# A change to a kernel

A Trainium2 kernel in raw Bass. Each change is traced through the code before it is run; then its result is given, and at the end why.

## The inputs

From the reference program:

~~~python
D_MODEL = 1024
BATCH = 1
SEQ = 512
DEPTH = 1
MIX_WIDTH = D_MODEL
FOURIER_WIDTH = MIX_WIDTH // 2
N_FOURIER_GROUPS = 4
FOURIER_GROUP = FOURIER_WIDTH // N_FOURIER_GROUPS
N_DIFF_HEADS = 4
DIFF_V_DIM = (MIX_WIDTH - FOURIER_WIDTH) // N_DIFF_HEADS
DIFF_QK_DIM = DIFF_V_DIM // 2
Q_WIDTH = N_DIFF_HEADS * 2 * DIFF_QK_DIM
V_WIDTH = N_DIFF_HEADS * DIFF_V_DIM
IN_COLS = FOURIER_WIDTH + 2 * Q_WIDTH + V_WIDTH
Q_BLOCK = 128
N_BUCKETS = 32
MAX_DISTANCE = 128
N_EXPERTS = 32
TOP_K = 4
D_FF = D_MODEL
SWIGLU_ALPHA = 1.702
SWIGLU_LIMIT = 7.0
MOE_BLOCK = 128
EPS = 1e-6
kernel_name = "hybrid_fourier_diffattn_moe_block"
_drawn_inputs = setup_inputs
def setup_inputs(seed: int = 0) -> dict:
    key = jax.random.key(seed)
    ks = jax.random.split(key, 24)
    f32 = jnp.float32
    L, D = DEPTH, D_MODEL
    nrm = lambda k, shape, s: jax.random.normal(k, shape, f32) * s
    return {
        "x": nrm(ks[0], (BATCH, SEQ, D), 1.0),
        "c": nrm(ks[1], (BATCH, D), 1.0),
        "w_ada": nrm(ks[2], (L, D, 6 * D), D ** -0.5),
        "b_ada": nrm(ks[3], (L, 6 * D), 0.1),
        "g_mix": 1.0 + nrm(ks[4], (L, D), 0.05),
        "w_in": nrm(ks[5], (L, D, IN_COLS), D ** -0.5),
        "w_fourier": nrm(ks[6], (L, N_FOURIER_GROUPS, FOURIER_GROUP, FOURIER_GROUP), FOURIER_GROUP ** -0.5),
        "q_norm_g": 1.0 + nrm(ks[7], (L, DIFF_QK_DIM), 0.05),
        "k_norm_g": 1.0 + nrm(ks[8], (L, DIFF_QK_DIM), 0.05),
        "lambda_q1": nrm(ks[9], (L, DIFF_QK_DIM), 0.1),
        "lambda_k1": nrm(ks[10], (L, DIFF_QK_DIM), 0.1),
        "lambda_q2": nrm(ks[11], (L, DIFF_QK_DIM), 0.1),
        "lambda_k2": nrm(ks[12], (L, DIFF_QK_DIM), 0.1),
        "g_subln": 1.0 + nrm(ks[13], (L, DIFF_V_DIM), 0.05),
        "w_out": nrm(ks[14], (L, MIX_WIDTH, D), MIX_WIDTH ** -0.5),
        "rel_bias": nrm(ks[15], (N_BUCKETS, N_DIFF_HEADS), 0.5),
        "g_ffn": 1.0 + nrm(ks[16], (L, D), 0.05),
        "w_router": nrm(ks[17], (L, D, N_EXPERTS), D ** -0.5),
        "b_router": nrm(ks[18], (L, N_EXPERTS), 0.01),
        "w1": nrm(ks[19], (L, N_EXPERTS, D, 2 * D_FF), D ** -0.5),
        "b1": nrm(ks[20], (L, N_EXPERTS, 2 * D_FF), 0.02),
        "w2": nrm(ks[21], (L, N_EXPERTS, D_FF, D), D_FF ** -0.5),
        "b2": nrm(ks[22], (L, N_EXPERTS, D), 0.02),
    }
def setup_inputs(seed=0):
    import zlib
    import numpy as np
    out = dict(_drawn_inputs(seed))
    spreads = {}
    factors = {'q_norm_g': 4.398,
     'k_norm_g': 4.345,
     'lambda_q1': 24.9,
     'lambda_k1': 31.008,
     'lambda_k2': 33.04,
     'b_router': 3.31,
     'b1': 6.949,
     'b2': 8.0,
     'lambda_q2': 8.0}
    for name, (base, spread) in spreads.items():
        noise = np.random.default_rng([zlib.crc32(name.encode()), seed]).standard_normal(out[name].shape)
        drawn = base * np.exp(spread * noise) if base else spread * noise
        out[name] = __import__('jax').numpy.asarray(drawn.astype(out[name].dtype))
    for name, factor in factors.items():
        out[name] = (out[name] * factor).astype(out[name].dtype)
    return out
~~~

## The kernel

This version passes the check below. Parts that the changes do not touch are left out, as marked.

~~~python
import math
import numpy as np
import concourse.bass as bass
from concourse import mybir
from contextlib import ExitStack
F32 = mybir.dt.float32
BF16 = mybir.dt.bfloat16
I32 = mybir.dt.int32
U32 = mybir.dt.uint32
ALU = mybir.AluOpType
ACT = mybir.ActivationFunctionType
AX = mybir.AxisListType
P = 128
D = 1024
S = 512
KD = D // P
NT = S // P
HEADS = 4
GROUPS = 4
DQK = 64
DV = 128
COLS = 2048
NBUCKET = 32
REL = 2 * S - 1
TW = S + (NT - 1) * P
NE = 32
TOPK = 4
SLOTS = 64
HALF = D // 2
MAXBLK = 64
NA = S * TOPK
EPS = 1e-6
LAM_INIT = 0.8 - 0.6 * math.exp(-0.3 * 0)
LIMIT = 7.0
ALPHA = 1.702
C_ID, C_ONE, C_UP, C_BLK = 0, 128, 256, 384
C_IOTA, C_THR, C_UEX, C_UIN, C_BI = 512, 544, 552, 648, 744
C_END = C_BI + MAXBLK + 1
SMALL_RING = 2048
def bass_encoder_block(nc, A, out):
    x_v = A["x"].rearrange("b (t p) d -> p (b t) d", p=P)
# ... lines 42 to 48 left out
    x1_dram = nc.dram_tensor("x1_dram", (S, D), F32).ap()
    h2_dram = nc.dram_tensor("h2_dram", (2 * S, HALF), F32).ap()
    y_dram = nc.dram_tensor("y_dram", (2 * NA, HALF), F32).ap()
    slot_dram = nc.dram_tensor("slot_dram", (SLOTS * MAXBLK, 1), I32).ap()
    bias_dram = nc.dram_tensor("bias_dram", (HEADS, REL + 1), F32).ap()
    skew_dram = nc.dram_tensor("skew_dram", (P, HEADS, REL + 1), F32).ap()
    ctx = ExitStack()
    with ctx:
        def sb(name, shape, dt=F32):
            return ctx.enter_context(nc.sbuf_tensor(name, shape, dt))
        def sem(name):
            return ctx.enter_context(nc.semaphore(name))
        WA = sb("WA", [P, 24576])
        WB = sb("WB", [P, 24576])
        WORK = sb("WORK", [P, 6144])
        cst = sb("cst", [P, C_END])
        cint = sb("cint", [P, 20], I32)
        mod = sb("mod", [P, 48])
        prm = sb("prm", [P, 64])
        vec = sb("vec", [P, 56])
        pcol = sb("pcol", [P, 15])
        brow = sb("brow", [1, NE])
# ... lines 71 to 73 left out
        gate = sb("gate", [P, NT, TOPK])
        gdense = sb("gdense", [P, NT, NE])
        table = sb("table", [1, NE + 1], I32)
        gcur = sb("gcur", [P, 1], I32)
        scur = sb("scur", [P, 1], I32)
        bank = [ctx.enter_context(nc.psum_tensor(f"bank{i}", [P, 512], F32)) for i in range(8)]
        ident = cst[:, C_ID:C_ID + P]
        ones = cst[:, C_ONE:C_ONE + P]
        upper = cst[:, C_UP:C_UP + P]
        blocks64 = cst[:, C_BLK:C_BLK + P]
        def k3(ap, n):
            return ap.rearrange("p (a n) -> p a n", n=n)
# ... lines 86 to 101 left out
        wr = k3(WB[:, 12032:12288], NE)
        xn2 = k3(WB[:, 4096:8192], D)
        mixT = k3(WB[:, 12288:16384], S)
        w_out = k3(WB[:, 16384:24576], D)
        h2T = k3(WB[:, 16384:20480], S)
        ebuf = [k3(b, S) for b in (WORK[:, 0:1024], WORK[:, 1024:2048], WB[:, 23552:24576])]
        aT = WORK[:, 2048:6144].rearrange("p (b k n) -> p b k n", b=2, k=NT)
        wf = WB[:, 13824:14336]
# ... lines 110 to 119 left out
        lgt = k3(WORK[:, rt0:rt0 + 128], NE)
        top = k3(WORK[:, rt0 + 128:rt0 + 160], 8)
        topi = k3(WORK[:, rt0 + 160:rt0 + 192], 8).bitcast(U32)
        topf = k3(WORK[:, rt0 + 192:rt0 + 208], TOPK)
        member = k3(WORK[:, rt0 + 208:rt0 + 336], NE)
        place = k3(WORK[:, rt0 + 336:rt0 + 464], NE)
        dest = WORK[:, rt0 + 464:rt0 + 480]
        desti = WORK[:, rt0 + 480:rt0 + 496].bitcast(I32)
        destr = WORK[:, rt0 + 496:rt0 + 512].bitcast(I32)
        onehot = WORK[:, rt0 + 512:rt0 + 1024].rearrange("p (t k e) -> p t k e", t=NT, k=TOPK)
        picked = WORK[:, rt0 + 1024:rt0 + 1536].rearrange("p (t k e) -> p t k e", t=NT, k=TOPK)
        empty = WORK[:, 1024:1056].bitcast(I32)
        slots = WORK[:, 1056:1056 + MAXBLK].bitcast(I32)
        slotq = WORK[:, 1120:1120 + MAXBLK].bitcast(I32)
        blkt = WORK[0:96, 1184:1184 + MAXBLK + 1]
        cntc = WORK[0:NE, 1250:1251]
        nbt = WORK[0:NE, 1252:1259]
        nbc = WORK[0:NE, 1260:1261]
        nbw = WORK[0:NE, 1264:1264 + P]
        expr = WORK[:, 1392:1424]
# ... lines 140 to 176 left out
        in_small = sem("in_small")
# ... lines 178 to 183 left out
        in_dft = sem("in_dft")
        in_wout = sem("in_wout")
        in_b1 = sem("in_b1")
        in_slots = sem("in_slots")
        in_w = [[sem(f"in_w{b}_{j}") for j in range(8)] for b in range(2)]
        bias_out = sem("bias_out")
        skew_out = sem("skew_out")
        empty_out = sem("empty_out")
        x1_out = sem("x1_out")
        h2_out = sem("h2_out")
        slot_out = sem("slot_out")
        out_done = [sem(f"out_done{i}") for i in range(2)]
        prm_tr = sem("prm_tr")
        bias_mm = sem("bias_mm")
# ... lines 198 to 206 left out
        pv_mm = sem("pv_mm")
        oss_mm = sem("oss_mm")
# ... lines 209 to 211 left out
        out_mm = sem("out_mm")
        h2_tr = sem("h2_tr")
        logit_mm = sem("logit_mm")
        rank_mm = sem("rank_mm")
        first_mm = sem("first_mm")
        x_tr = sem("x_tr")
        up_mm = [sem(f"up_mm{i}") for i in range(2)]
        act_tr = sem("act_tr")
        down_half = sem("down_half")
# ... lines 221 to 224 left out
        v_chain = sem("v_chain")
# ... lines 226 to 240 left out
        x1_ok = sem("x1_ok")
        h2_ok = sem("h2_ok")
        h2T_v = sem("h2T_v")
        lgt_ok = sem("lgt_ok")
        dif_ok = sem("dif_ok")
        member_ok = sem("member_ok")
        nb_ok = sem("nb_ok")
        table_ok = sem("table_ok")
        dest_ok = sem("dest_ok")
        idx_ok = sem("idx_ok")
        glu_ok = sem("glu_ok")
        lin_ok = sem("lin_ok")
        act_ok = sem("act_ok")
# ... lines 254 to 276 left out
        h2T_a = sem("h2T_a")
        gexp_ok = sem("gexp_ok")
        sig_ok = sem("sig_ok")
        xT_ok = sem("xT_ok")
        actT_ok = sem("actT_ok")
        grow_ok = sem("grow_ok")
        p_chain = sem("p_chain")
        empty_ok = sem("empty_ok")
        b1_ok = sem("b1_ok")
        gcur_ok = sem("gcur_ok")
        gfirst_ok = sem("gfirst_ok")
        gathered = sem("gathered")
        scattered = sem("scattered")
# ... lines 290 to 296 left out
        PAIRS = NE // 2
        NSMALL = 6
        @block.sync
        def _(sp):
# ... lines 301 to 303 left out
            def load_ada(pair):
                for i in range(2):
                    sp.dma_start(wada[i], wada_v[:, :, (2 * pair + i) * D:(2 * pair + i + 1) * D]).then_inc(in_ada[i], 16)
# ... lines 307 to 325 left out
            def load_w1(e, b, n):
                sp.dma_start(w1b[b][:, 8 * n:8 * n + 8, :], w1_v[:, e, :, 512 * n:512 * n + 512])\
                    .then_inc(in_w[b][(n % 2) * 2 + n // 2], 16)
            def load_w2(e, b, part, half):
                k0 = half * 4 + part * 2
                sp.dma_start(w2b[b][:, k0:k0 + 2, :], w2_v[:, e, k0:k0 + 2, :])\
                    .then_inc(in_w[b][4 + part * 2 + half], 16)
# ... lines 333 to 337 left out
            sp.wait_ge(row_mm, 3)
            sp.dma_start(wr, wr_v).then_inc(in_wr, 16)
            sp.wait_ge(prob_tr, 16)
            sp.dma_start(w_out[:, KD - 1:KD, :], wout_v[:, KD - 1:KD, :]).then_inc(in_wout, 16)
            sp.wait_ge(pv_mm, HEADS)
            for r in range(3):
                sp.dma_start(b1raw[32 * r:32 * r + 32, :], A["b1"].rearrange("l e n -> (l e) n")).then_inc(in_b1, 16)
            sp.wait_ge(mixo_ok, HEADS)
            for part in range(2):
                for half in range(2):
                    load_w2(0, 0, part, half)
            for t in range(NT):
                sp.wait_ge(x1_ok, t + 1)
                sp.dma_start(x1_dram.rearrange("(t p) d -> p t d", p=P)[:, t, :], x[:, t, :]).then_inc(x1_out, 16)
                sp.wait_ge(h2_ok, t + 1)
                sp.dma_start(h2_dram.rearrange("(t p h) d -> p t (h d)", p=P, h=2)[:, t, :], xn2[:, t, :]).then_inc(h2_out, 16)
            sp.wait_ge(x1_out, 16 * NT)
            sp.wait_ge(h2_out, 16 * NT)
            sp.wait_ge(logit_mm, 1)
            for n in (0, 2, 1, 3):
                load_w1(1, 1, n)
            for part in range(2):
                for half in range(2):
                    load_w2(1, 1, part, half)
            sp.wait_ge(slot_out, 16 * NT * TOPK)
            for half in range(2):
                sp.dma_start(slots[64 * half:64 * half + 64, :], slot_dram.rearrange("(s b) o -> s (b o)", b=MAXBLK))\
                    .then_inc(in_slots, 16)
            sp.wait_ge(table_ok, 1)
            with sp.Fori(1, PAIRS) as i:
                for b in range(2):
                    last = sp.value_load(table[0:1, bass.ds(2 * i - 1 + b, 1)], min_val=1, max_val=MAXBLK)
                    e = 2 * i + b
                    def underway(j):
                        if j >= 3:
                            sp.wait_ge(in_w[b][j - 3], 16 * (i + 1))
                        else:
                            sp.wait_ge(in_w[1 - b][j + 5], 16 * (i + b))
                    sp.wait_ge(table_ok, 1)
                    for j, (used, n) in enumerate(((up_mm[0], 0), (up_mm[0], 2), (up_mm[1], 1), (up_mm[1], 3))):
                        sp.wait_ge(used, last)
# ... lines 379 to 398 left out
        def _(pe):
# ... lines 400 to 482 left out
            def modulation_row(r):
                pe.wait_ge(diag_ok, r + 1)
                if r >= 1:
                    pe.wait_ge(row_ok, r)
                for c in range(2):
                    last = pe.matmul(bank[6 + c][:, :], ones, diag[:, c * 512:(c + 1) * 512], start=True, stop=True)
                last.then_inc(row_mm, 1)
# ... lines 490 to 492 left out
            for n in range(16 + 6):
# ... lines 494 to 516 left out
                if n >= 6 and n % 4 == 2 and n <= 18:
# ... lines 518 to 523 left out
                    for k in range(NT):
                        last = pe.matmul(bank[6][:, :], v[:, k, hh * DV:(hh + 1) * DV],
                                         aT[:, hh % 2, k, :], start=(k == 0), stop=(k == NT - 1))
                    last.then_inc(pv_mm, 1)
            pe.wait_ge(mixo_ok, HEADS)
            pe.wait_ge(in_wout, 32)
            for i in range(8):
                if i >= 4:
                    pe.wait_ge(x1_ok, (i - 4) // 2 + 1)
                for k in range(KD):
                    last = pe.matmul(bank[i % 4][:, :], mixT[:, k, (i // 2) * P:(i // 2 + 1) * P],
                                     w_out[:, k, (i % 2) * 512:(i % 2) * 512 + 512], start=(k == 0), stop=(k == KD - 1))
                last.then_inc(out_mm, 1)
            pe.wait_ge(h2_ok, NT)
            for j in range(KD):
                if j >= 4:
                    pe.wait_ge(h2T_v if j % 2 else h2T_a, (j - 4) // 2 + 1)
                for t in range(NT):
                    last = pe.transpose(bank[j % 4][:, t * P:(t + 1) * P], xn2[:, t, j * P:(j + 1) * P], ident)
                last.then_inc(h2_tr, 1)
            pe.wait_ge(h2T_a, KD // 2)
            pe.wait_ge(h2T_v, KD // 2)
            pe.wait_ge(in_wr, 16)
            for t in range(NT):
                for k in range(KD):
                    pe.matmul(bank[4][:, t * NE:(t + 1) * NE], h2T[:, k, t * P:(t + 1) * P], wr[:, k, :],
                              start=(k == 0), stop=False)
                last = pe.matmul(bank[4][:, t * NE:(t + 1) * NE], ones[0:1, :], brow[0:1, :], start=False, stop=True)
            last.then_inc(logit_mm, 1)
            pe.wait_ge(member_ok, 1)
            for t in range(NT):
                for u in range(t + 1):
                    pe.matmul(bank[5][:, t * NE:(t + 1) * NE], upper if u == t else ones, member[:, u, :],
                              start=(u == 0), stop=(u == t))
            for t in range(NT):
                last = pe.matmul(bank[6][0:NE, 0:1], member[:, t, :], ones[:, 0:1], start=(t == 0), stop=(t == NT - 1))
            last.then_inc(rank_mm, 1)
            pe.wait_ge(nb_ok, 1)
            pe.matmul(bank[7][:, 0:NE + 1], nbw, upper[0:NE, 0:NE + 1], start=True, stop=True)
            pe.matmul(bank[3][0:96, 0:1], cst[0:NE, C_UEX:C_UEX + 96], nbc, start=True, stop=True)
            pe.matmul(bank[3][0:96, 1:2], cst[0:NE, C_UIN:C_UIN + 96], nbc, start=True, stop=True).then_inc(first_mm, 1)
            def turn_rows(b):
                pe.wait_ge(gathered, 16 * (b + 1))
                for c in range(4):
                    last = pe.transpose(bank[2][:, c * P:(c + 1) * P], xg[:, c * P:(c + 1) * P], ident)
                last.then_inc(x_tr, 1)
            def expert_block(b, buf, nth):
# ... lines 571 to 573 left out
                for part in range(2):
                    for half in range(2):
                        pe.wait_ge(ready[2 * part + half], 16 * nth)
                        n = 2 * half + part
                        o = bank[part][64 * half:64 * half + 64, :]
# ... lines 579 to 632 left out
        def output_root(act, h):
            act.wait_ge(oss_mm, h + 1)
            act.activation(qk[:, 4 + h, :], bank[7][:, :], ACT.Sqrt, bias=oeps, scale=1.0 / DV).then_inc(o_root, 1)
        @block.scalar
        def _(act):
# ... lines 638 to 655 left out
            def qk_norm_root(g):
                act.wait_ge(qkss_mm, g + 1)
                if g >= 2:
                    act.wait_ge(qk_ok, g - 1)
                act.activation(ebuf[1][:, g % 2, :], bank[4 + g % 2][:, :], ACT.Ln, bias=epsc, scale=1.0 / DQK)\
                    .then_inc(qk_ln, 1)
                act.wait_ge(qk_ln, g + 1)
                act.activation(ebuf[1][:, g % 2, :], ebuf[1][:, g % 2, :], ACT.Exp, scale=-0.5).then_inc(qk_root, 1)
# ... lines 664 to 692 left out
            for n in range(16 + 6):
# ... lines 694 to 709 left out
                if 2 <= n <= 17:
# ... lines 711 to 713 left out
                    if h >= 2:
                        act.wait_ge(pv_mm, h - 1)
                    act.activation(aT[:, h % 2, :, qt * P:(qt + 1) * P],
                                   bank[4 + i % 2][:, :].rearrange("p (k q) -> p k q", k=NT), ACT.Copy)\
# ... lines 718 to 720 left out
            for t in range(NT):
                act.wait_ge(x1_ok, t + 1)
                act.activation(xn2[:, t, :], x[:, t, :], ACT.Square, accum_out=ssq2[:, t:t + 1]).then_inc(sq2_ok, 1)
                act.wait_ge(sq2_ok, t + 1)
                act.activation(rstd2[:, t:t + 1], ssq2[:, t:t + 1], ACT.Sqrt, bias=epsc, scale=1.0 / D)\
                    .then_inc(root2_ok, 1)
            for j in range(0, KD, 2):
                act.wait_ge(h2_tr, j + 1)
                act.activation(h2T[:, j, :], bank[j % 4][:, :], ACT.Copy).then_inc(h2T_a, 1)
            act.wait_ge(dif_ok, 1)
            act.activation(gate[:, :, :], gate[:, :, :], ACT.Exp).then_inc(gexp_ok, 1)
            def copy_rows():
                act.activation(WORK[:, 512:1024], bank[2][:, :], ACT.Copy).then_inc(xT_ok, 1)
            act.wait_ge(x_tr, 1)
            copy_rows()
            act.wait_ge(table_ok, 1)
            total = act.value_load(table[0:1, NE:NE + 1], min_val=NE, max_val=MAXBLK)
            with act.Fori(0, total) as b:
# ... lines 739 to 752 left out
        def _(dve):
            count = [0]
            def link(ins):
                count[0] += 1
                ins.then_inc(v_chain, 1)
                dve.wait_ge(v_chain, count[0])
# ... lines 759 to 810 left out
            def qk_norm(g):
                dve.wait_ge(qk_root, g + 1)
                r = ebuf[1][:, g % 2, :]
                dve.scalar_tensor_tensor(out=qk[:, g, :], in0=qk[:, g, :], scalar=qg[:, g // 4:g // 4 + 1], in1=r,
                                         op0=ALU.mult, op1=ALU.mult).then_inc(qk_ok, 1)
# ... lines 816 to 828 left out
            def output_norm(h):
                dve.wait_ge(o_root, h + 1)
                link(dve.reciprocal(qk[:, 4 + h, :], qk[:, 4 + h, :]))
                dve.scalar_tensor_tensor(out=mixT[:, 4 + h, :], in0=bank[6][:, :], scalar=gsub, in1=qk[:, 4 + h, :],
                                         op0=ALU.mult, op1=ALU.mult).then_inc(mixo_ok, 1)
# ... lines 834 to 858 left out
            dve.wait_ge(row_ok, 3)
            def residual(t):
                for c in range(2):
                    i = 2 * t + c
                    cs = slice(c * 512, (c + 1) * 512)
                    dve.wait_ge(out_mm, i + 1)
                    link(dve.tensor_tensor(xn2[:, t, cs], bank[i % 4][:, :], gate_row[:, cs], ALU.mult))
                dve.tensor_tensor(x[:, t, :], x[:, t, :], xn2[:, t, :], ALU.add).then_inc(x1_ok, 1)
            def modulate(t):
                dve.wait_ge(root2_ok, t + 1)
                link(dve.reciprocal(rstd2[:, t:t + 1], rstd2[:, t:t + 1]))
                link(dve.scalar_tensor_tensor(out=xn2[:, t, :], in0=x[:, t, :], scalar=rstd2[:, t:t + 1], in1=scale_row,
                                              op0=ALU.mult, op1=ALU.mult))
                dve.tensor_tensor(xn2[:, t, :], xn2[:, t, :], shift_row, ALU.add).then_inc(h2_ok, 1)
            for t in range(NT + 1):
                if t < NT:
                    residual(t)
                if t:
                    modulate(t - 1)
            for j in range(1, KD, 2):
                dve.wait_ge(h2_tr, j + 1)
                dve.tensor_copy(h2T[:, j, :], bank[j % 4][:, :]).then_inc(h2T_v, 1)
            dve.wait_ge(b1_ok, 1)
            dve.wait_ge(logit_mm, 1)
            link(dve.tensor_copy(lgt.rearrange("p t e -> p (t e)"), bank[4][:, 0:NT * NE]))
            for t in range(NT):
                link(dve.max(top[:, t, :], lgt[:, t, :]))
                link(dve.max_index(topi[:, t, :], top[:, t, :], lgt[:, t, :]))
            dve.tensor_tensor(gate[:, :, :], top[:, :, 0:TOPK], top[:, :, 0:1].to_broadcast([P, NT, TOPK]), ALU.subtract)\
                .then_inc(dif_ok, 1)
            link(dve.tensor_copy(topf, topi[:, :, 0:TOPK]))
            for t in range(NT):
                for k in range(TOPK):
                    last = dve.tensor_scalar(onehot[:, t, k, :], cst[:, C_IOTA:C_IOTA + NE], topf[:, t, k:k + 1], None,
                                             ALU.is_equal)
            link(last)
            dve.tensor_reduce(member, onehot.rearrange("p t k e -> p t e k"), axis=AX.X, op=ALU.add).then_inc(member_ok, 1)
            dve.wait_ge(gexp_ok, 1)
            link(dve.tensor_reduce(dest[:, 0:NT], gate[:, :, :], axis=AX.X, op=ALU.add))
            link(dve.reciprocal(dest[:, 0:NT], dest[:, 0:NT]))
# ... lines 899 to 902 left out
                                         .to_broadcast([P, TOPK, NE]), ALU.mult)
            link(last)
            link(dve.tensor_reduce(gdense[:, :, :], picked.rearrange("p t k e -> p t e k"), axis=AX.X, op=ALU.add))
            dve.wait_ge(rank_mm, 1)
            link(dve.tensor_copy(cntc, bank[6][0:NE, 0:1]))
            link(dve.tensor_scalar(nbt, cst[0:NE, C_THR:C_THR + 7], cntc, None, ALU.is_lt))
            link(dve.tensor_reduce(nbc, nbt, axis=AX.X, op=ALU.add))
            link(dve.tensor_scalar_add(nbc, nbc, 1.0))
            dve.tensor_scalar(nbw, ones[0:NE, :], nbc, None, ALU.mult).then_inc(nb_ok, 1)
            dve.wait_ge(first_mm, 1)
            link(dve.tensor_scalar(expr, bank[7][:, 0:NE], float(SLOTS), None, ALU.mult))
            dve.tensor_copy(table[0:1, :], bank[7][0:1, 0:NE + 1]).then_inc(table_ok, 1)
            link(dve.tensor_copy(lims, bank[3][0:96, 0:2]))
            bi = cst[0:96, C_BI:C_BI + MAXBLK + 1]
            link(dve.tensor_scalar(blkt, bi, lims[:, 0:1], None, ALU.is_ge))
            link(dve.scalar_tensor_tensor(out=own[:, :], in0=bi, scalar=lims[:, 1:2], in1=blkt, op0=ALU.is_lt, op1=ALU.mult))
            link(dve.tensor_tensor(place, bank[5][:, 0:NT * NE].rearrange("p (t e) -> p t e", e=NE),
                                   expr.rearrange("p (o e) -> p o e", o=1).to_broadcast([P, NT, NE]), ALU.add))
            for t in range(NT):
                last = dve.tensor_tensor(picked[:, t], onehot[:, t], place[:, t, :].rearrange("p (o e) -> p o e", o=1)
                                         .to_broadcast([P, TOPK, NE]), ALU.mult)
            link(last)
            link(dve.tensor_reduce(dest.rearrange("p (t k) -> p t k", k=TOPK), picked, axis=AX.X, op=ALU.add))
            link(dve.tensor_copy(desti, dest))
            def whole(i, n):
                return cint[:, i:i + 1].to_broadcast([P, n])
            link(dve.tensor_tensor(destr, desti, whole(17, NT * TOPK), ALU.bitwise_and))
            link(dve.tensor_scalar(destr, destr, MAXBLK, None, ALU.mult))
            link(dve.tensor_tensor(desti, desti, whole(18, NT * TOPK), ALU.logical_shift_right))
            dve.tensor_tensor(destr, destr, desti, ALU.add).then_inc(dest_ok, 1)
            dve.wait_ge(in_slots, 32)
            link(dve.tensor_tensor(slotq, slots, whole(19, MAXBLK), ALU.logical_shift_right))
            link(dve.tensor_scalar(slotq, slotq, S - 1, 2, ALU.min, ALU.mult))
            link(dve.memset(gidx[:, MAXBLK:MAXBLK + 1], 0))
            link(dve.memset(sidx[:, MAXBLK:MAXBLK + 1], 0))
            hc = whole(16, MAXBLK)
            link(dve.tensor_tensor(gidx[:, 0:MAXBLK], slotq, hc, ALU.add))
            link(dve.tensor_scalar(slots, slots, 2, None, ALU.mult))
            dve.tensor_tensor(sidx[:, 0:MAXBLK], slots, hc, ALU.add).then_inc(idx_ok, 1)
            dve.wait_ge(idx_ok, 1)
            total = dve.value_load(table[0:1, NE:NE + 1], min_val=NE, max_val=MAXBLK)
            with dve.Fori(0, total) as b:
                for part in range(2):
                    c = slice(256 * part, 256 * part + 256)
                    z = bank[part][:, :].rearrange("p (f two) -> p f two", two=2)
                    dve.wait_ge(up_mm[part], b + 1)
                    dve.tensor_scalar(glu[:, c], z[:, :, 0], LIMIT, None, ALU.min).then_inc(glu_ok, 1)
                    dve.tensor_scalar(lin[:, c], z[:, :, 1], LIMIT, -LIMIT, ALU.min, ALU.max).then_inc(lin_ok, 1)
                    dve.wait_ge(lin_ok, 4 * b + 1 + 2 * part)
                    dve.wait_ge(glu_ok, 2 * b + 1 + part)
# ... lines 953 to 984 left out
        def _(pool):
            count = [0]
            def link(ins):
                count[0] += 1
                ins.then_inc(p_chain, 1)
                pool.wait_ge(p_chain, count[0])
# ... lines 991 to 995 left out
                for j in range(KD):
                    last = pool.tensor_scalar(diag[:, j * P:(j + 1) * P], ident, cols[:, j:j + 1], None, ALU.mult)
                last.then_inc(diag_ok, 1)
            pool.wait_ge(pv_mm, HEADS)
            pool.wait_ge(oss_mm, HEADS)
            pool.memset(empty, NA).then_inc(empty_ok, 1)
            pool.wait_ge(empty_ok, 1)
            pool.dma_start(slot_dram.rearrange("(p n) o -> p (n o)", p=P), empty).then_inc(empty_out, 16)
            pool.wait_ge(empty_out, 16)
            pool.wait_ge(in_b1, 48)
            link(pool.tensor_copy(b1s, b1raw))
            link(pool.tensor_tensor(b1raw, b1raw, b1s, ALU.subtract))
            for r in range(1, 3):
                for q in range(r, 3):
                    rows = slice(32 * q, 32 * q + 32)
                    link(pool.tensor_copy(b1s[rows, :], b1raw[rows, :]))
                    if q > r:
                        link(pool.tensor_tensor(b1raw[rows, :], b1raw[rows, :], b1s[rows, :], ALU.subtract))
            pool.memset(scur[:, :], 0).then_inc(b1_ok, 1)
            pool.wait_ge(dest_ok, 1)
            pool.wait_ge(in_small, 16 * NSMALL)
            for i in range(NT * TOPK):
                pool.indirect_dma_start(slot_dram, bass.IndirectOffsetOnAxis(ap=destr[:, i:i + 1], axis=0),
                                        cint[:, i:i + 1], None).then_inc(slot_out, 16)
            def gather():
                pool.indirect_dma_start(xg, None, h2_dram, bass.IndirectOffsetOnAxis(ap=gcur[:, 0:1], axis=0),
                                        bounds_check=2 * S - 1, oob_is_err=False)\
                    .then_inc(gathered, 16)
            def choose(b):
                pool.tensor_copy(pick[:, :], own[:, bass.ds(b, 1)].to_broadcast([96, SLOTS])).then_inc(pick_ok, 1)
            def settled(since=idx_ok, value=1):
                pool.wait_ge(since, value)
            pool.wait_ge(idx_ok, 1)
            pool.wait_ge(h2_out, 16 * NT)
            pool.tensor_copy(gcur[:, :], gidx[:, 0:1]).then_inc(gfirst_ok, 1)
            pool.tensor_copy(scur[:, :], sidx[:, 0:1]).then_inc(ysb_free, 1)
            choose(0)
            pool.wait_ge(gfirst_ok, 1)
# ... lines 1034 to 1058 left out
_INS = ["x", "c", "w_ada", "b_ada", "g_mix", "w_in", "w_fourier", "q_norm_g", "k_norm_g", "lambda_q1", "lambda_k1",
        "lambda_q2", "lambda_k2", "g_subln", "w_out", "rel_bias", "g_ffn", "w_router", "b_router", "w1", "b1", "w2", "b2"]
_PACKED = ["c", "g_mix", "g_ffn", "b_ada", "q_norm_g", "k_norm_g", "g_subln", "lambda_q1", "lambda_k1", "lambda_q2",
           "lambda_k2"]
def tables():
    f = np.float32
    const = np.zeros((P, C_END), f)
# ... lines 1066 to 1072 left out
    const[0:NE, C_UEX:C_UEX + 96] = np.tile(e[:, None] < e[None, :], (1, 3))
    const[0:NE, C_UIN:C_UIN + 96] = np.tile(e[:, None] <= e[None, :], (1, 3))
    const[:, C_BI:C_BI + MAXBLK + 1] = np.arange(MAXBLK + 1)
    ci = np.zeros((P, 20), np.int32)
    p = np.arange(P)
    for t in range(NT):
        for k in range(TOPK):
            ci[:, t * TOPK + k] = (t * P + p) * TOPK + k
    ci[:, 16:20] = np.stack([p // SLOTS, np.full(P, SLOTS - 1), np.full(P, 6), np.full(P, 2)], 1)
    c = np.arange(DV)
    ang = 2 * np.pi * (np.outer(c, c) % DV) / DV
    chan = np.concatenate([np.cos(ang), np.sin(ang)], 1).astype(f)
# ... lines 1085 to 1098 left out
def kernel(**inputs):
# ... lines 1100 to 1115 left out
    A = {n: nc.dram_tensor(n, a.shape, mybir.dt.from_np(a.dtype), kind="ExternalInput").ap() for n, a in arrays.items()}
    out = nc.dram_tensor("out", (1, S, D), F32, kind="ExternalOutput").ap()
# ... lines 1118 to 1121 left out
~~~

## The check

Each version is built for the chip and then run in the instruction-level simulator with its race detector on. The run must end, and the outputs must be finite and agree with the reference within bounds. A version can fail by a data race, a semaphore race, a deadlock, NaN or inf, wrong values, a read of memory that it has not written, or a refusal by the build. The simulator fills memory that was never written with NaN and refuses most reads of bytes that still belong to an earlier tile.

## Change 1, to the kernel above

~~~diff
--- before.py
+++ after.py
@@ -35,7 +35,8 @@
 ALPHA = 1.702
 C_ID, C_ONE, C_UP, C_BLK = 0, 128, 256, 384
 C_IOTA, C_THR, C_UEX, C_UIN, C_BI = 512, 544, 552, 648, 744
-C_END = C_BI + MAXBLK + 1
+C_ASG = C_BI + MAXBLK + 1
+C_END = C_ASG + NT * TOPK
 SMALL_RING = 2048
 def bass_encoder_block(nc, A, out):
     x_v = A["x"].rearrange("b (t p) d -> p (b t) d", p=P)
@@ -49,7 +50,6 @@
     x1_dram = nc.dram_tensor("x1_dram", (S, D), F32).ap()
     h2_dram = nc.dram_tensor("h2_dram", (2 * S, HALF), F32).ap()
     y_dram = nc.dram_tensor("y_dram", (2 * NA, HALF), F32).ap()
-    slot_dram = nc.dram_tensor("slot_dram", (SLOTS * MAXBLK, 1), I32).ap()
     bias_dram = nc.dram_tensor("bias_dram", (HEADS, REL + 1), F32).ap()
     skew_dram = nc.dram_tensor("skew_dram", (P, HEADS, REL + 1), F32).ap()
     ctx = ExitStack()
@@ -62,7 +62,7 @@
         WB = sb("WB", [P, 24576])
         WORK = sb("WORK", [P, 6144])
         cst = sb("cst", [P, C_END])
-        cint = sb("cint", [P, 20], I32)
+        cint = sb("cint", [P, 4], I32)
         mod = sb("mod", [P, 48])
         prm = sb("prm", [P, 64])
         vec = sb("vec", [P, 56])
@@ -103,7 +103,7 @@
         xn2 = k3(WB[:, 4096:8192], D)
         mixT = k3(WB[:, 12288:16384], S)
         w_out = k3(WB[:, 16384:24576], D)
-        h2T = k3(WB[:, 16384:20480], S)
+        h2T = mixT
         ebuf = [k3(b, S) for b in (WORK[:, 0:1024], WORK[:, 1024:2048], WB[:, 23552:24576])]
         aT = WORK[:, 2048:6144].rearrange("p (b k n) -> p b k n", b=2, k=NT)
         wf = WB[:, 13824:14336]
@@ -128,7 +128,10 @@
         destr = WORK[:, rt0 + 496:rt0 + 512].bitcast(I32)
         onehot = WORK[:, rt0 + 512:rt0 + 1024].rearrange("p (t k e) -> p t k e", t=NT, k=TOPK)
         picked = WORK[:, rt0 + 1024:rt0 + 1536].rearrange("p (t k e) -> p t k e", t=NT, k=TOPK)
-        empty = WORK[:, 1024:1056].bitcast(I32)
+        dests = WORK[:, 1024:1024 + NT * TOPK]
+        destb = WORK[:, 1040:1040 + NT * TOPK]
+        slothot = k3(WORK[:, 1536:3584], P)
+        blkhot = k3(WORK[:, 0:NT * TOPK * MAXBLK], MAXBLK)
         slots = WORK[:, 1056:1056 + MAXBLK].bitcast(I32)
         slotq = WORK[:, 1120:1120 + MAXBLK].bitcast(I32)
         blkt = WORK[0:96, 1184:1184 + MAXBLK + 1]
@@ -184,14 +187,11 @@
         in_dft = sem("in_dft")
         in_wout = sem("in_wout")
         in_b1 = sem("in_b1")
-        in_slots = sem("in_slots")
         in_w = [[sem(f"in_w{b}_{j}") for j in range(8)] for b in range(2)]
         bias_out = sem("bias_out")
         skew_out = sem("skew_out")
-        empty_out = sem("empty_out")
         x1_out = sem("x1_out")
         h2_out = sem("h2_out")
-        slot_out = sem("slot_out")
         out_done = [sem(f"out_done{i}") for i in range(2)]
         prm_tr = sem("prm_tr")
         bias_mm = sem("bias_mm")
@@ -212,8 +212,10 @@
         out_mm = sem("out_mm")
         h2_tr = sem("h2_tr")
         logit_mm = sem("logit_mm")
+        count_mm = sem("count_mm")
         rank_mm = sem("rank_mm")
         first_mm = sem("first_mm")
+        slot_mm = sem("slot_mm")
         x_tr = sem("x_tr")
         up_mm = [sem(f"up_mm{i}") for i in range(2)]
         act_tr = sem("act_tr")
@@ -247,6 +249,7 @@
         nb_ok = sem("nb_ok")
         table_ok = sem("table_ok")
         dest_ok = sem("dest_ok")
+        slothot_ok = sem("slothot_ok")
         idx_ok = sem("idx_ok")
         glu_ok = sem("glu_ok")
         lin_ok = sem("lin_ok")
@@ -281,8 +284,8 @@
         actT_ok = sem("actT_ok")
         grow_ok = sem("grow_ok")
         p_chain = sem("p_chain")
-        empty_ok = sem("empty_ok")
         b1_ok = sem("b1_ok")
+        blkhot_ok = sem("blkhot_ok")
         gcur_ok = sem("gcur_ok")
         gfirst_ok = sem("gfirst_ok")
         gathered = sem("gathered")
@@ -349,20 +352,18 @@
             for t in range(NT):
                 sp.wait_ge(x1_ok, t + 1)
                 sp.dma_start(x1_dram.rearrange("(t p) d -> p t d", p=P)[:, t, :], x[:, t, :]).then_inc(x1_out, 16)
+                if t == NT - 1:
+                    sp.wait_ge(out_mm, 2 * NT)
+                    for part in range(2):
+                        for half in range(2):
+                            load_w2(1, 1, part, half)
                 sp.wait_ge(h2_ok, t + 1)
                 sp.dma_start(h2_dram.rearrange("(t p h) d -> p t (h d)", p=P, h=2)[:, t, :], xn2[:, t, :]).then_inc(h2_out, 16)
             sp.wait_ge(x1_out, 16 * NT)
             sp.wait_ge(h2_out, 16 * NT)
-            sp.wait_ge(logit_mm, 1)
+            sp.wait_ge(logit_mm, NT)
             for n in (0, 2, 1, 3):
                 load_w1(1, 1, n)
-            for part in range(2):
-                for half in range(2):
-                    load_w2(1, 1, part, half)
-            sp.wait_ge(slot_out, 16 * NT * TOPK)
-            for half in range(2):
-                sp.dma_start(slots[64 * half:64 * half + 64, :], slot_dram.rearrange("(s b) o -> s (b o)", b=MAXBLK))\
-                    .then_inc(in_slots, 16)
             sp.wait_ge(table_ok, 1)
             with sp.Fori(1, PAIRS) as i:
                 for b in range(2):
@@ -526,42 +527,60 @@
                                          aT[:, hh % 2, k, :], start=(k == 0), stop=(k == NT - 1))
                     last.then_inc(pv_mm, 1)
             pe.wait_ge(mixo_ok, HEADS)
+            def turn_h2(t):
+                pe.wait_ge(h2_ok, t + 1)
+                if t:
+                    pe.wait_ge(h2T_a, t)
+                    pe.wait_ge(h2T_v, t)
+                for k in range(KD):
+                    last = pe.transpose(bank[4 + k // 4][:, (k % 4) * P:(k % 4 + 1) * P], xn2[:, t, k * P:(k + 1) * P], ident)
+                last.then_inc(h2_tr, 1)
+            def router(t):
+                pe.wait_ge(h2T_a, t + 1)
+                pe.wait_ge(h2T_v, t + 1)
+                for k in range(KD):
+                    pe.matmul(bank[7][:, t * NE:(t + 1) * NE], h2T[:, k, t * P:(t + 1) * P], wr[:, k, :],
+                              start=(k == 0), stop=False)
+                pe.matmul(bank[7][:, t * NE:(t + 1) * NE], ones[0:1, :], brow[0:1, :], start=False, stop=True)\
+                    .then_inc(logit_mm, 1)
             pe.wait_ge(in_wout, 32)
-            for i in range(8):
-                if i >= 4:
-                    pe.wait_ge(x1_ok, (i - 4) // 2 + 1)
-                for k in range(KD):
-                    last = pe.matmul(bank[i % 4][:, :], mixT[:, k, (i // 2) * P:(i // 2 + 1) * P],
-                                     w_out[:, k, (i % 2) * 512:(i % 2) * 512 + 512], start=(k == 0), stop=(k == KD - 1))
-                last.then_inc(out_mm, 1)
-            pe.wait_ge(h2_ok, NT)
-            for j in range(KD):
-                if j >= 4:
-                    pe.wait_ge(h2T_v if j % 2 else h2T_a, (j - 4) // 2 + 1)
-                for t in range(NT):
-                    last = pe.transpose(bank[j % 4][:, t * P:(t + 1) * P], xn2[:, t, j * P:(j + 1) * P], ident)
-                last.then_inc(h2_tr, 1)
-            pe.wait_ge(h2T_a, KD // 2)
-            pe.wait_ge(h2T_v, KD // 2)
             pe.wait_ge(in_wr, 16)
             for t in range(NT):
-                for k in range(KD):
-                    pe.matmul(bank[4][:, t * NE:(t + 1) * NE], h2T[:, k, t * P:(t + 1) * P], wr[:, k, :],
-                              start=(k == 0), stop=False)
-                last = pe.matmul(bank[4][:, t * NE:(t + 1) * NE], ones[0:1, :], brow[0:1, :], start=False, stop=True)
-            last.then_inc(logit_mm, 1)
-            pe.wait_ge(member_ok, 1)
-            for t in range(NT):
+                for c in range(2):
+                    i = 2 * t + c
+                    if i >= 4:
+                        pe.wait_ge(x1_ok, t - 1)
+                    for k in range(KD):
+                        last = pe.matmul(bank[i % 4][:, :], mixT[:, k, t * P:(t + 1) * P],
+                                         w_out[:, k, c * 512:c * 512 + 512], start=(k == 0), stop=(k == KD - 1))
+                    last.then_inc(out_mm, 1)
+                    if c == 0 and t >= 2:
+                        router(t - 2)
+                if t >= 1:
+                    turn_h2(t - 1)
+            router(NT - 2)
+            turn_h2(NT - 1)
+            router(NT - 1)
+            for t in range(NT):
+                pe.wait_ge(member_ok, t + 1)
+                if t == NT - 1:
+                    for u in range(NT):
+                        last = pe.matmul(bank[5][0:NE, 0:1], member[:, u, :], ones[:, 0:1], start=(u == 0), stop=(u == NT - 1))
+                    last.then_inc(count_mm, 1)
                 for u in range(t + 1):
-                    pe.matmul(bank[5][:, t * NE:(t + 1) * NE], upper if u == t else ones, member[:, u, :],
-                              start=(u == 0), stop=(u == t))
-            for t in range(NT):
-                last = pe.matmul(bank[6][0:NE, 0:1], member[:, t, :], ones[:, 0:1], start=(t == 0), stop=(t == NT - 1))
+                    last = pe.matmul(bank[6][:, t * NE:(t + 1) * NE], upper if u == t else ones, member[:, u, :],
+                                     start=(u == 0), stop=(u == t))
             last.then_inc(rank_mm, 1)
             pe.wait_ge(nb_ok, 1)
-            pe.matmul(bank[7][:, 0:NE + 1], nbw, upper[0:NE, 0:NE + 1], start=True, stop=True)
+            pe.matmul(bank[4][:, 0:NE + 1], nbw, upper[0:NE, 0:NE + 1], start=True, stop=True)
             pe.matmul(bank[3][0:96, 0:1], cst[0:NE, C_UEX:C_UEX + 96], nbc, start=True, stop=True)
             pe.matmul(bank[3][0:96, 1:2], cst[0:NE, C_UIN:C_UIN + 96], nbc, start=True, stop=True).then_inc(first_mm, 1)
+            for j in range(NT * TOPK):
+                pe.wait_ge(slothot_ok, j + 1)
+                pe.wait_ge(blkhot_ok, j + 1)
+                last = pe.matmul(bank[5][:, 0:MAXBLK], slothot[:, j, :], blkhot[:, j, :], start=(j == 0),
+                                 stop=(j == NT * TOPK - 1))
+            last.then_inc(slot_mm, 1)
             def turn_rows(b):
                 pe.wait_ge(gathered, 16 * (b + 1))
                 for c in range(4):
@@ -724,9 +743,9 @@
                 act.wait_ge(sq2_ok, t + 1)
                 act.activation(rstd2[:, t:t + 1], ssq2[:, t:t + 1], ACT.Sqrt, bias=epsc, scale=1.0 / D)\
                     .then_inc(root2_ok, 1)
-            for j in range(0, KD, 2):
-                act.wait_ge(h2_tr, j + 1)
-                act.activation(h2T[:, j, :], bank[j % 4][:, :], ACT.Copy).then_inc(h2T_a, 1)
+                for u in ([t - 1] if 0 < t < NT - 1 else [t - 1, t] if t else []):
+                    act.wait_ge(h2_tr, u + 1)
+                    act.activation(h2T[:, 0:4, u * P:(u + 1) * P], k3(bank[4][:, :], P), ACT.Copy).then_inc(h2T_a, 1)
             act.wait_ge(dif_ok, 1)
             act.activation(gate[:, :, :], gate[:, :, :], ACT.Exp).then_inc(gexp_ok, 1)
             def copy_rows():
@@ -870,53 +889,50 @@
                 link(dve.scalar_tensor_tensor(out=xn2[:, t, :], in0=x[:, t, :], scalar=rstd2[:, t:t + 1], in1=scale_row,
                                               op0=ALU.mult, op1=ALU.mult))
                 dve.tensor_tensor(xn2[:, t, :], xn2[:, t, :], shift_row, ALU.add).then_inc(h2_ok, 1)
-            for t in range(NT + 1):
-                if t < NT:
-                    residual(t)
-                if t:
-                    modulate(t - 1)
-            for j in range(1, KD, 2):
-                dve.wait_ge(h2_tr, j + 1)
-                dve.tensor_copy(h2T[:, j, :], bank[j % 4][:, :]).then_inc(h2T_v, 1)
-            dve.wait_ge(b1_ok, 1)
-            dve.wait_ge(logit_mm, 1)
-            link(dve.tensor_copy(lgt.rearrange("p t e -> p (t e)"), bank[4][:, 0:NT * NE]))
-            for t in range(NT):
+            def copy_h2T(t):
+                dve.wait_ge(h2_tr, t + 1)
+                dve.tensor_copy(h2T[:, 4:8, t * P:(t + 1) * P], k3(bank[5][:, :], P)).then_inc(h2T_v, 1)
+            def choose(t):
+                dve.wait_ge(logit_mm, t + 1)
+                link(dve.tensor_copy(lgt[:, t, :], bank[7][:, t * NE:(t + 1) * NE]))
                 link(dve.max(top[:, t, :], lgt[:, t, :]))
                 link(dve.max_index(topi[:, t, :], top[:, t, :], lgt[:, t, :]))
-            dve.tensor_tensor(gate[:, :, :], top[:, :, 0:TOPK], top[:, :, 0:1].to_broadcast([P, NT, TOPK]), ALU.subtract)\
-                .then_inc(dif_ok, 1)
-            link(dve.tensor_copy(topf, topi[:, :, 0:TOPK]))
-            for t in range(NT):
+                link(dve.tensor_copy(topf[:, t, :], topi[:, t, 0:TOPK]))
                 for k in range(TOPK):
                     last = dve.tensor_scalar(onehot[:, t, k, :], cst[:, C_IOTA:C_IOTA + NE], topf[:, t, k:k + 1], None,
                                              ALU.is_equal)
-            link(last)
-            dve.tensor_reduce(member, onehot.rearrange("p t k e -> p t e k"), axis=AX.X, op=ALU.add).then_inc(member_ok, 1)
-            dve.wait_ge(gexp_ok, 1)
-            link(dve.tensor_reduce(dest[:, 0:NT], gate[:, :, :], axis=AX.X, op=ALU.add))
-            link(dve.reciprocal(dest[:, 0:NT], dest[:, 0:NT]))
-            link(dve.tensor_tensor(gate[:, :, :], gate[:, :, :],
-                                   dest[:, 0:NT].rearrange("p (t o) -> p t o", o=1).to_broadcast([P, NT, TOPK]), ALU.mult))
-            for t in range(NT):
-                last = dve.tensor_tensor(picked[:, t], onehot[:, t], gate[:, t, :].rearrange("p (k o) -> p k o", o=1)
-                                         .to_broadcast([P, TOPK, NE]), ALU.mult)
-            link(last)
-            link(dve.tensor_reduce(gdense[:, :, :], picked.rearrange("p t k e -> p t e k"), axis=AX.X, op=ALU.add))
-            dve.wait_ge(rank_mm, 1)
-            link(dve.tensor_copy(cntc, bank[6][0:NE, 0:1]))
+                link(last)
+                dve.tensor_reduce(member[:, t, :], onehot[:, t].rearrange("p k e -> p e k"), axis=AX.X, op=ALU.add)\
+                    .then_inc(member_ok, 1)
+            for t in range(NT):
+                residual(t)
+                if t >= 1:
+                    copy_h2T(t - 1)
+                modulate(t)
+                if t == 2:
+                    dve.wait_ge(b1_ok, 1)
+                if t >= 2:
+                    choose(t - 2)
+            copy_h2T(NT - 1)
+            choose(NT - 2)
+            choose(NT - 1)
+            dve.tensor_tensor(gate[:, :, :], top[:, :, 0:TOPK], top[:, :, 0:1].to_broadcast([P, NT, TOPK]), ALU.subtract)\
+                .then_inc(dif_ok, 1)
+            dve.wait_ge(count_mm, 1)
+            link(dve.tensor_copy(cntc, bank[5][0:NE, 0:1]))
             link(dve.tensor_scalar(nbt, cst[0:NE, C_THR:C_THR + 7], cntc, None, ALU.is_lt))
             link(dve.tensor_reduce(nbc, nbt, axis=AX.X, op=ALU.add))
             link(dve.tensor_scalar_add(nbc, nbc, 1.0))
             dve.tensor_scalar(nbw, ones[0:NE, :], nbc, None, ALU.mult).then_inc(nb_ok, 1)
             dve.wait_ge(first_mm, 1)
-            link(dve.tensor_scalar(expr, bank[7][:, 0:NE], float(SLOTS), None, ALU.mult))
-            dve.tensor_copy(table[0:1, :], bank[7][0:1, 0:NE + 1]).then_inc(table_ok, 1)
+            link(dve.tensor_scalar(expr, bank[4][:, 0:NE], float(SLOTS), None, ALU.mult))
+            dve.tensor_copy(table[0:1, :], bank[4][0:1, 0:NE + 1]).then_inc(table_ok, 1)
             link(dve.tensor_copy(lims, bank[3][0:96, 0:2]))
             bi = cst[0:96, C_BI:C_BI + MAXBLK + 1]
             link(dve.tensor_scalar(blkt, bi, lims[:, 0:1], None, ALU.is_ge))
             link(dve.scalar_tensor_tensor(out=own[:, :], in0=bi, scalar=lims[:, 1:2], in1=blkt, op0=ALU.is_lt, op1=ALU.mult))
-            link(dve.tensor_tensor(place, bank[5][:, 0:NT * NE].rearrange("p (t e) -> p t e", e=NE),
+            dve.wait_ge(rank_mm, 1)
+            link(dve.tensor_tensor(place, bank[6][:, 0:NT * NE].rearrange("p (t e) -> p t e", e=NE),
                                    expr.rearrange("p (o e) -> p o e", o=1).to_broadcast([P, NT, NE]), ALU.add))
             for t in range(NT):
                 last = dve.tensor_tensor(picked[:, t], onehot[:, t], place[:, t, :].rearrange("p (o e) -> p o e", o=1)
@@ -926,19 +942,35 @@
             link(dve.tensor_copy(desti, dest))
             def whole(i, n):
                 return cint[:, i:i + 1].to_broadcast([P, n])
-            link(dve.tensor_tensor(destr, desti, whole(17, NT * TOPK), ALU.bitwise_and))
-            link(dve.tensor_scalar(destr, destr, MAXBLK, None, ALU.mult))
-            link(dve.tensor_tensor(desti, desti, whole(18, NT * TOPK), ALU.logical_shift_right))
-            dve.tensor_tensor(destr, destr, desti, ALU.add).then_inc(dest_ok, 1)
-            dve.wait_ge(in_slots, 32)
-            link(dve.tensor_tensor(slotq, slots, whole(19, MAXBLK), ALU.logical_shift_right))
-            link(dve.tensor_scalar(slotq, slotq, S - 1, 2, ALU.min, ALU.mult))
+            link(dve.tensor_tensor(destr, desti, whole(1, NT * TOPK), ALU.bitwise_and))
+            link(dve.tensor_tensor(desti, desti, whole(2, NT * TOPK), ALU.logical_shift_right))
+            dve.tensor_copy(destb, desti)
+            dve.tensor_copy(dests, destr).then_inc(dest_ok, 1)
+            dve.wait_ge(dest_ok, 1)
+            count64 = cst[:, C_BI:C_BI + SLOTS].rearrange("p (o s) -> p o s", o=1).to_broadcast([P, 2, SLOTS])
+            for j in range(NT * TOPK):
+                dve.tensor_scalar(slothot[:, j, :].rearrange("p (h s) -> p h s", h=2), count64, dests[:, j:j + 1], None, ALU.is_equal)\
+                    .then_inc(slothot_ok, 1)
             link(dve.memset(gidx[:, MAXBLK:MAXBLK + 1], 0))
             link(dve.memset(sidx[:, MAXBLK:MAXBLK + 1], 0))
-            hc = whole(16, MAXBLK)
+            dve.wait_ge(slot_mm, 1)
+            link(dve.tensor_scalar_add(slots, bank[5][:, 0:MAXBLK], float(NA)))
+            link(dve.tensor_tensor(slotq, slots, whole(3, MAXBLK), ALU.logical_shift_right))
+            link(dve.tensor_scalar(slotq, slotq, S - 1, 2, ALU.min, ALU.mult))
+            hc = whole(0, MAXBLK)
             link(dve.tensor_tensor(gidx[:, 0:MAXBLK], slotq, hc, ALU.add))
             link(dve.tensor_scalar(slots, slots, 2, None, ALU.mult))
             dve.tensor_tensor(sidx[:, 0:MAXBLK], slots, hc, ALU.add).then_inc(idx_ok, 1)
+            dve.wait_ge(gexp_ok, 1)
+            link(dve.tensor_reduce(dest[:, 0:NT], gate[:, :, :], axis=AX.X, op=ALU.add))
+            link(dve.reciprocal(dest[:, 0:NT], dest[:, 0:NT]))
+            link(dve.tensor_tensor(gate[:, :, :], gate[:, :, :],
+                                   dest[:, 0:NT].rearrange("p (t o) -> p t o", o=1).to_broadcast([P, NT, TOPK]), ALU.mult))
+            for t in range(NT):
+                last = dve.tensor_tensor(picked[:, t], onehot[:, t], gate[:, t, :].rearrange("p (k o) -> p k o", o=1)
+                                         .to_broadcast([P, TOPK, NE]), ALU.mult)
+            link(last)
+            link(dve.tensor_reduce(gdense[:, :, :], picked.rearrange("p t k e -> p t e k"), axis=AX.X, op=ALU.add))
             dve.wait_ge(idx_ok, 1)
             total = dve.value_load(table[0:1, NE:NE + 1], min_val=NE, max_val=MAXBLK)
             with dve.Fori(0, total) as b:
@@ -996,12 +1028,6 @@
                 for j in range(KD):
                     last = pool.tensor_scalar(diag[:, j * P:(j + 1) * P], ident, cols[:, j:j + 1], None, ALU.mult)
                 last.then_inc(diag_ok, 1)
-            pool.wait_ge(pv_mm, HEADS)
-            pool.wait_ge(oss_mm, HEADS)
-            pool.memset(empty, NA).then_inc(empty_ok, 1)
-            pool.wait_ge(empty_ok, 1)
-            pool.dma_start(slot_dram.rearrange("(p n) o -> p (n o)", p=P), empty).then_inc(empty_out, 16)
-            pool.wait_ge(empty_out, 16)
             pool.wait_ge(in_b1, 48)
             link(pool.tensor_copy(b1s, b1raw))
             link(pool.tensor_tensor(b1raw, b1raw, b1s, ALU.subtract))
@@ -1013,10 +1039,9 @@
                         link(pool.tensor_tensor(b1raw[rows, :], b1raw[rows, :], b1s[rows, :], ALU.subtract))
             pool.memset(scur[:, :], 0).then_inc(b1_ok, 1)
             pool.wait_ge(dest_ok, 1)
-            pool.wait_ge(in_small, 16 * NSMALL)
-            for i in range(NT * TOPK):
-                pool.indirect_dma_start(slot_dram, bass.IndirectOffsetOnAxis(ap=destr[:, i:i + 1], axis=0),
-                                        cint[:, i:i + 1], None).then_inc(slot_out, 16)
+            for j in range(NT * TOPK):
+                pool.tensor_scalar(blkhot[:, j, :], cst[:, C_BI:C_BI + MAXBLK], destb[:, j:j + 1],
+                                   cst[:, C_ASG + j:C_ASG + j + 1], ALU.is_equal, ALU.mult).then_inc(blkhot_ok, 1)
             def gather():
                 pool.indirect_dma_start(xg, None, h2_dram, bass.IndirectOffsetOnAxis(ap=gcur[:, 0:1], axis=0),
                                         bounds_check=2 * S - 1, oob_is_err=False)\
@@ -1073,12 +1098,11 @@
     const[0:NE, C_UEX:C_UEX + 96] = np.tile(e[:, None] < e[None, :], (1, 3))
     const[0:NE, C_UIN:C_UIN + 96] = np.tile(e[:, None] <= e[None, :], (1, 3))
     const[:, C_BI:C_BI + MAXBLK + 1] = np.arange(MAXBLK + 1)
-    ci = np.zeros((P, 20), np.int32)
     p = np.arange(P)
     for t in range(NT):
         for k in range(TOPK):
-            ci[:, t * TOPK + k] = (t * P + p) * TOPK + k
-    ci[:, 16:20] = np.stack([p // SLOTS, np.full(P, SLOTS - 1), np.full(P, 6), np.full(P, 2)], 1)
+            const[:, C_ASG + t * TOPK + k] = (t * P + p) * TOPK + k - NA
+    ci = np.stack([p // SLOTS, np.full(P, SLOTS - 1), np.full(P, 6), np.full(P, 2)], 1).astype(np.int32)
     c = np.arange(DV)
     ang = 2 * np.pi * (np.outer(c, c) % DV) / DV
     chan = np.concatenate([np.cos(ang), np.sin(ang)], 1).astype(f)
~~~

### Trace

1. Hunks in order.
   - `C_ASG`/`C_END`: `cst` gains 16 columns and `cint` loses 16. `slot_dram` is removed.
   - `h2T = mixT`, WB 12288:16384.
   - `dests`, `destb`, `slothot`, `blkhot` are placed in WORK. `empty` goes.
   - Semaphores: `in_slots`, `empty_out`, `slot_out`, `empty_ok` go. `count_mm`, `slot_mm`, `slothot_ok`, `blkhot_ok` come.
   - SP: `load_w2(1, 1, ...)` moves up behind `out_mm` 8. `logit_mm` is awaited at NT. The slot reload goes.
   - PE: projection, transposes (banks 4, 5) and router (bank 7) are interleaved. Count moves to bank 5, rank to bank 6, table to bank 4, and the slot matmul uses bank 5.
   - ACT: h2T copies go into the norm loop.
   - DVE: `copy_h2T`, `choose`, one-hot slots; gate normalisation moves after `idx_ok`.
   - Pool: the empty fill and scatters go; `blkhot` comes.
   - `tables()`: `ci` has 4 columns, and `const` holds the assignment minus NA.

2. Space and names. `cst` goes from 809 to 825 columns (+64 bytes) and `cint` from 80 to 16 bytes (-64), so the sum is unchanged. The semaphore count is -4 +4. The indices `whole(0..3)` match the stack `p // SLOTS, SLOTS - 1, 6, 2`.

3. Does `h2T = mixT` overwrite projection input still in use? ACT and DVE write columns of tile u after `h2_tr` u+1. PE signals that from `turn_h2(u)`, issued after the projection matmuls of tiles u and u+1 (u = 3: after tile 3). TensorE matmuls complete in program order, so mixT column block u has been read. Other blocks are disjoint bytes. `h2_tr` orders it.

4. Deadlock, by hand.
   - t=0: out_mm 2, x1_ok 1, root2_ok 1, h2_ok 1.
   - t=1: PE finishes i=2,3, then `turn_h2(0)` on h2_ok 1. DVE runs `residual(1)`, `copy_h2T(0)` on h2_tr 1, then `modulate(1)` on root2_ok 2. ACT signals root2_ok 2 before it waits for h2_tr 1.
   - t=2: i=4 and 5 need x1_ok 1. `router(0)` needs h2T_a 1 and h2T_v 1. `turn_h2(1)` needs h2_ok 2. DVE `choose(0)` needs logit_mm 1 and b1_ok, and Pool reaches b1_ok without DVE's routing.
   - t=3: i=6 and 7 need x1_ok 2, `router(1)` needs h2T at 2, and `turn_h2(2)` needs h2_ok 3. ACT takes u=2 and u=3 after root2_ok 4.
   - Tail: `router(2)`, `turn_h2(3)` on h2_ok 4, `router(3)`. DVE runs `copy_h2T(3)`, `choose(2)`, `choose(3)`.
   - Each signal is produced earlier than its wait needs, and SP's out_mm 8 is reached before h2_ok 4. No cycle appears.

5. Banks 4 and 5. `turn_h2(t)` writes both and signals once. ACT reads 4 and DVE reads 5; the next turn waits `h2T_a` t and `h2T_v` t. Table in bank 4 and count in bank 5 come after `router(3)`, which waited both at 4. Banks 4, 5, 6, 7 of the attention phase are released through `mixo_ok` HEADS, since o_root and `output_norm` precede it. These are ordered.

6. Bank 7: does the router of one tile write it while DVE copies another tile's logits? Writer: `pe.matmul(bank[7][:, t * NE:(t + 1) * NE], ...)` with waits `h2T_a` t+1 and `h2T_v` t+1. Reader: `dve.tensor_copy(lgt[:, t, :], bank[7][:, t * NE:(t + 1) * NE])` after `logit_mm` t+1. The columns differ (0:32 against 32:64), so no bytes overlap. All 128 partitions of one bank are touched by both.
   - `choose(0)` against `router(1)`: `router(1)` needs h2T_v 2, which `copy_h2T(1)` gives before `modulate(2)`. `choose(0)` follows `modulate(2)` and, beside b1_ok, needs only logit_mm 1. Neither waits on the other.
   - `choose(0)` against `router(2)`: `router(2)` needs h2T_v 3, from `copy_h2T(2)`, which DVE runs after `choose(0)`. Ordered.
   - `choose(1)` against `router(2)`: h2T_v 3 is signalled before `modulate(3)`, `choose(1)` comes after it. Unordered.
   - `choose(2)` against `router(3)`: h2T_v 4 comes from `copy_h2T(3)`, and the very next DVE read is the bank 7 copy for tile 2, with logit_mm 3 already given. `router(3)` is released by the same increment (with h2T_a 4). The two start close together.

7. Is that a conflict although columns are disjoint? The Trainium skill's PSUM page says that a TensorE write and a VectorE read in one bank and one 32-partition quadrant collide, disjoint columns included, and that semaphores must guard by bank and quadrant. The old code wrote all logits before one `logit_mm`, so this exposure is new. Nothing printed makes PE wait for DVE's copy.

8. Slot matmul. `slothot` [P, 16, 128] fills WORK 1536:3584 and `blkhot` 0:1024. PE waits both counters at j+1, and each has one incrementing engine. Each slot has one assignment, so the sum is asg - 2048 or 0, and adding NA gives asg or 2048, exact in fp32. Bank 5's earlier count was copied to `cntc` before `dest_ok`. Whether `rt0` lies clear of 1536:3584 is in an unprinted line.

9. Pool. `destb` is copied before `dests`, whose increment Pool awaits on the in-order DVE queue. `cst` was read by Pool for `ident` and by DVE before `dest_ok`. The removed `in_small` wait guarded `cint`, which Pool no longer reads. `b1s` keeps `in_b1` 48, which SP raises after pv_mm; its location is unprinted.

10. Gate after `idx_ok`. `dest` and `picked` are rewritten after their last routing reads, each linked. `onehot` is kept. DVE's first `glu` comes after `gdense`, so any reader behind the expert results is ordered. The early readers of `gdense`, if any, are in left-out lines.

11. SP. `load_w2(1, 1)` waits out_mm 8, the last read of `w_out`. The w1 loads wait `logit_mm` NT, the last read of `h2T` and `wr`. Per-piece semaphores keep their counts.

12. Weighing. Routing arithmetic, waits and space hold as printed. The one finding is bank 7: `router(t + 1)` writing beside the `choose(t)` copy, unordered in three places and close in time at the last. The bytes are disjoint, so an address-only detector would not report it; a bank-level one would. The forecast is a PSUM bank conflict, with real doubt on that point.

Verdict before the run: it fails with a data race (chance of passing: 41 in 100).

### Result

The version failed with a data race.

~~~text
PsumBankConflict: PSUM bank conflict (core 0): DVE READ(bank7) and the earlier PE WRITE(bank7) both use PSUM bank 7, partitions 0-31, and nothing orders them: the earlier instruction is PE instruction #539 and engine DVE is only synchronized with PE instructions through #525.
Prior Instruction I-987 :  PE Matmult out=[dt.float32@bank7_set+32:[[512, 128], [1, 32]]] in=[dt.float32@WB_set+12192:[[24576, 128], [1, 32]], dt.float32@WB_set+14976:[[24576, 128], [1, 128]]] start_tensor_calc=False stop_tensor_calc=False tile_size=(128, 128) tile_position=(0, 0) 
Current Instruction I-2107 : DVE TensorCopy wait:S[logit_mm]>=1 out=[dt.float32@WORK_set+3584:[[6144, 128], [1, 32]]] in=[dt.float32@bank7_set:[[512, 128], [1, 32]]]  update:S[v_chain]++1
~~~

## Trying a fix

Step 6 found it: the DVE read with `logit_mm`>=1 is `choose(0)`; the PE write at `bank7_set+32` is `router(1)`. Before each router overwrites the bank, PE needs the previous copy finished. `member_ok` t follows that linked copy, covering all three unordered pairs.

~~~diff
--- before.py
+++ after.py
@@ -539,4 +539,6 @@
                 pe.wait_ge(h2T_a, t + 1)
                 pe.wait_ge(h2T_v, t + 1)
+                if t:
+                    pe.wait_ge(member_ok, t)
                 for k in range(KD):
                     pe.matmul(bank[7][:, t * NE:(t + 1) * NE], h2T[:, k, t * P:(t + 1) * P], wr[:, k, :],
~~~

`router(t)` now follows the copy in `choose(t - 1)`. No cycle appears: `choose(0)` needs `out_mm` 6, `choose(1)` needs `out_mm` 8 and `h2_tr` 3, and `choose(2)` needs `h2_tr` 4, all issued by PE before the new waits. No space or semaphore is added. The remaining risk is a hidden fault later, chiefly gate normalisation after `idx_ok` against left-out expert code sharing WORK. Chance of passing: 72 in 100.

The patched version passed the check.

The run confirms that ordering each router after the preceding `choose` clears the conflict; the patched version was not run on a chip. The patch cures the fault but adds more order than needed: `member_ok` follows the copy, maximum, one-hot and reduction, so `router(t)` can no longer overlap the rest of `choose(t - 1)`. "overwrites the bank" is wrong: each router writes its own 32 columns. The forecast's worry about left-out expert code was a guess.

## Why change 1 failed

Bank and partition quadrant decide, not columns: the Trainium skill's PSUM page says that a TensorE write overlapping a VectorE read there raises `PSUM_COLLISION` and corrupts the read on a chip. Before the change one `logit_mm` increment followed all four tiles, so the logits copy came after every router write.

The trace in hindsight. Step 6 decided it: for `choose(0)` against `router(1)`, "Neither waits on the other" holds. Step 7 supplied the rule of bank and quadrant.

Step 7's "Nothing printed makes PE wait for DVE's copy" is too wide. The rank phase's `member_ok` waits do, and step 6 itself orders `router(2)` behind `choose(0)` through `h2T_v` 3. It holds for neighbouring tiles.

Steps 6 and 12 stressed the last pair ("close in time at the last"), a guess about timing; the message shows the first.

The result settles step 12's doubt: the checker reports by bank and partitions. The message also settles step 8's: `lgt` at `WORK_set+3584` gives rt0 = 3584, where `slothot` ends. Steps 9 and 10 left the place of `b1s` and early `gdense` readers to unprinted lines; the patched version passed with both as they were.

To carry over. When a change lets two of TensorE, ScalarE and VectorE access PSUM at the same time, as the per-tile signals did here, check each such pair of accesses by PSUM bank and quadrant, not by column, and order those that share both.
